# A change to a kernel

A Trainium2 kernel in Tile. Each change is traced through the code before it is run; then its result is given, and at the end why.

## The inputs

From the reference program:

~~~python
D_MODEL = 1024
BATCH = 1
SEQ = 512
DEPTH = 1
HEAD_DIM = 64
MIX_WIDTH = D_MODEL
A_HEADS = (MIX_WIDTH // 2) // HEAD_DIM
A_KV_HEADS = 2
A_GROUP = A_HEADS // A_KV_HEADS
B_HEADS = (MIX_WIDTH // 2) // HEAD_DIM
WINDOW = 128
BLOCK = 128
D_FF = 4 * D_MODEL
EPS = 1e-6
A_Q_W = A_HEADS * HEAD_DIM
A_KV_W = A_KV_HEADS * HEAD_DIM
B_W = B_HEADS * HEAD_DIM
IN_SPLITS = tuple(np.cumsum([A_Q_W, A_KV_W, A_KV_W, B_W, B_W, B_W]).tolist())
IN_WIDTH = A_Q_W + 2 * A_KV_W + 3 * B_W + B_HEADS
GRID_W = 64
CTX_LEN = 256
MIX_WIDTH_2 = D_MODEL
POOL_WIDTH = MIX_WIDTH_2 // 2
N_POOL_GROUPS = 4
POOL_GROUP_DIM = POOL_WIDTH // N_POOL_GROUPS
POOL_WINDOWS = (2, 4, 8, 16)
ATTN_WIDTH = MIX_WIDTH_2 - POOL_WIDTH
N_HEADS = 8
HEAD_DIM_2 = ATTN_WIDTH // N_HEADS
NA_KH = 8
NA_KW = 16
NA_QB = 16
NA_KB = 32
NA_NCB = GRID_W // NA_QB
D_FF_2 = 4 * D_MODEL
N_MOD = 6
_drawn_inputs = setup_inputs
def setup_inputs(seed=0):
    out = dict(first_inputs(seed))
    for name, value in second_inputs(seed + 1).items():
        if name != "x":
            out[name + "_2"] = value
    return out
def setup_inputs(seed=0):
    import zlib
    import numpy as np
    out = dict(_drawn_inputs(seed))
    spreads = {}
    factors = {'attn_norm_g': 4.817,
     'q_norm_a': 8.0,
     'k_norm_a': 8.0,
     'q_norm_b': 8.0,
     'k_norm_b': 8.0,
     'mlp_norm_g': 3.333,
     'ctx_2': 3.126,
     'b_mod_2': 3.074,
     'g_pre_mix_2': 16.209,
     'g_post_mix_2': 26.472,
     'g_post_mlp_2': 25.096,
     'pool_scale_2': 23.256,
     'rpb_2': 200.0,
     'sink_logits': 60.426,
     'c_ctx_2': 3.772,
     'g_pre_mlp_2': 7.008}
    for name, (base, spread) in spreads.items():
        noise = np.random.default_rng([zlib.crc32(name.encode()), seed]).standard_normal(out[name].shape)
        drawn = base * np.exp(spread * noise) if base else spread * noise
        out[name] = __import__('jax').numpy.asarray(drawn.astype(out[name].dtype))
    for name, factor in factors.items():
        out[name] = (out[name] * factor).astype(out[name].dtype)
    return out
~~~

## The kernel

This version passes the check below. Parts that the changes do not touch are left out, as marked.

~~~python
import numpy as np
from contextlib import ExitStack, nullcontext
import concourse.bass as bass
import concourse.tile as tile
from concourse import mybir
from concourse.masks import make_identity
F32 = mybir.dt.float32
F32R = mybir.dt.float32r
AF = mybir.ActivationFunctionType
ALU = mybir.AluOpType
AX = mybir.AxisListType
PSUM = bass.MemoryType.PSUM
DRAM = bass.MemoryType.DRAM
P = 128
SEQ = 512
D = 1024
NT = SEQ // P
KC = D // P
FF = 4 * D
NJ = FF // P
# ... lines 21 to 28 left out
C_TRI = 384
# ... lines 30 to 34 left out
def shape_constants():
# ... lines 36 to 44 left out
    c[:, C_TRI:C_TRI + 896] = tri
    r = np.arange(P)
    used = r < 32
    m = r % 4
    for j, (a, val) in enumerate(((2, 1.0), (3, 1.0), (0, 1.0), (0, -1.0), (1, -1.0), (2, 1.0))):
        if j == 2:
            c[:, C_COEF + j] = used & ((m == 0) | (m == 1))
        elif j == 5:
            c[:, C_COEF + j] = used & ((m == 2) | (m == 3))
        else:
            c[:, C_COEF + j] = np.where(used & (m == a), val, 0.0)
    for g, w in enumerate(WINDOWS):
        lo = w // 2
        hi = w - 1 - lo
        t = np.arange(SEQ)
        cnt = np.clip(t + hi + 1, 0, SEQ) - np.clip(t - lo, 0, SEQ)
        ratio = (np.float32(w) / cnt.astype(np.float32)).astype(np.float32)
        c[:, C_EDGE + 16 * g:C_EDGE + 16 * g + 8] = ratio[:8]
        c[:, C_EDGE + 16 * g + 8:C_EDGE + 16 * g + 16] = ratio[-8:]
    for h in range(8):
        c[:, C_PSEL + h] = r // 4 == h
    for ty, n in enumerate((0, 1, 3)):
        i = np.arange(P) % 16
        qcol = 16 * n + i
        st = np.clip(qcol - 8, 0, 48)[:, None]
        kc = KC0[n] + np.arange(32)[None, :]
        ok = (kc >= st) & (kc < st + 16)
        c[:, C_NAM + 32 * ty:C_NAM + 32 * ty + 32] = np.where(ok, 0.0, -BIG)
    return c
RAWS = 2
KB = 3
C1 = 0
KPG = (1, 3)
NSP = 5
MORE = (0, 1)
EARLY = (2, 1)
A1 = (0, 1, 2)
XR = (3, 5, 7)
A2 = (0, 1, 5, 2, 6)
S2 = (5, 6, 7)
RB2 = 2
RBX = (1, 1)
KPS2 = (2, 0, 1, 3)
LOP = 0
OT = True
DT = False
QKB = 9
PARTS = 5
LA = 2
CA = 0.8
CB = 0.8
RA = (1.2, 1.5)
# ... lines 97 to 103 stand in the diff
SQUARES = ("m1", "m2")
TURN = "vavp"
TURNA = "vvvp"
TURNB = "vvva"
def interleave(main, filler, ratio):
    owed = 0.0
    for c in main:
        owed += ratio * c
        while owed > 0:
            f = next(filler, None)
            if f is None:
                break
            owed -= f
    for _ in filler:
        pass
class Build:
    def __init__(self, tc, a, out):
        self.tc, self.nc, self.a, self.out = tc, tc.nc, a, out
        self.last_turn = None
    def ps(self, tag, name):
        banks = self.rings[tag]
        banks.append(banks.pop(0))
        return self.psum.tile([P, 512], F32, tag=f"bank{banks[-1]}", name=name)
    def banks(self, **rings):
        self.rings = {tag: list(banks) for tag, banks in rings.items()}
    def split(self, hi, lo, src, eng=None):
        self.nc.scalar.activation(out=hi, in_=src, func=AF.Copy)
        self.last_split = (eng or self.nc.vector).tensor_tensor(out=lo, in0=src, in1=hi.bitcast(F32), op=ALU.subtract)
    def mm3(self, out, lh, ll, rh, rl, start, stop):
        mm = self.nc.tensor.matmul
        mm(out=out, lhsT=lh, rhs=rh, start=start, stop=False)
        mm(out=out, lhsT=lh, rhs=rl, start=False, stop=False)
        self.last_mm = mm(out=out, lhsT=ll, rhs=rh, start=False, stop=stop)
    def raw(self, name):
        return self.wp.tile([P, 1024], F32, tag="raw", name=name, bufs=RAWS)
    def part(self, which, name, dt=F32R, shape=(P, 1024)):
        return self.wp.tile(list(shape), dt, tag=which, name=name, bufs=PARTS)
    def weights(self, name, srcs, a, b, gain=None, eng=None):
        return self.parts(name, self.fetch(name, srcs, a, b), a, b, gain, eng)
    def fetch(self, name, srcs, a, b, rv=None):
        rv = (self.raw(name) if rv is None else rv)[:, 0:a * b].rearrange("p (a b) -> p a b", a=a)
        for o, src in srcs:
            self.nc.sync.dma_start(out=rv[:, :, o:o + src.shape[2]], in_=src)
        return rv
    def parts(self, name, rv, a, b, gain=None, eng=None, own=None):
        vh = (own[0] if own else self.part("wh", name + "h"))[:, 0:a * b].rearrange("p (a b) -> p a b", a=a)
        vl = (own[1] if own else self.part("wl", name + "l"))[:, 0:a * b].rearrange("p (a b) -> p a b", a=a)
        if gain is None:
            self.split(vh, vl, rv, eng)
# ... lines 153 to 168 left out
    def kview(self, w, k0, nk, c0, nc_):
        return w[k0 * P:(k0 + nk) * P, c0:c0 + nc_].rearrange("(k p) e -> p k e", p=P)
    def rstd(self, ss, n, width, name, r=None):
# ... lines 172 to 174 left out
        nc.gpsimd.tensor_scalar(out=ss, in0=ss, scalar1=1.0 / width, scalar2=EPS, op0=ALU.mult, op1=ALU.add)
# ... lines 176 to 189 left out
    def mod_T(self, x, cols_, quads, t, name, r=None, tiles=None):
        nc = self.nc
        xr, vtag = tiles or (self.ep.tile([P, D], F32, tag="xr", name=name + "x", bufs=2), "v")
# ... lines 193 to 197 left out
        for qd in range(2):
            pt = self.turned(xr, qd, name)
            v = self.ep.tile([P, 4, P], F32, tag=vtag, name=f"{name}v{qd}", bufs=2 if vtag == "v" else MRAW)
            for j in range(4):
# ... lines 202 to 205 left out
                else:
                    nc.vector.tensor_scalar(out=v[:, j], in0=pt[:, j], scalar1=gain, scalar2=shift, op0=ALU.mult, op1=ALU.add)
# ... lines 208 to 219 left out
    def run(self):
        tc, nc, a = self.tc, self.nc, self.a
        with ExitStack() as es:
            self.psum = es.enter_context(tc.tile_pool(name="psum", bufs=1, space=PSUM))
# ... lines 224 to 228 left out
            self.wp = es.enter_context(tc.tile_pool(name="wp", bufs=1))
# ... lines 230 to 239 left out
            with ExitStack() as ph:
                self.banks(x=(0, 1), o=(2,), t=(3, 4, 7), s=(5, 6))
                self.attention_one(ph)
            with ExitStack() as both:
                self.xc = both.enter_context(tc.tile_pool(name="xc", bufs=1, reuse_waits="tile"))
                with ExitStack() as ph:
                    self.banks(a=A1, t=(3, 4))
                    self.xp = ph.enter_context(tc.tile_pool(name="xp", bufs=1, reuse_waits="tile"))
                    self.ep = ph.enter_context(tc.tile_pool(name="ep", bufs=2, reuse_waits="tile"))
                    hxT = self.dense_one()
                with ExitStack() as ph:
                    self.banks(x=(0, 1), o=(2,), t=(3, 4), s=(5, 6, 7))
                    self.attention_two(ph, hxT)
            with ExitStack() as ph:
                self.banks(a=A2, t=(3, 4))
                self.xp = ph.enter_context(tc.tile_pool(name="xp2", bufs=1, reuse_waits="tile"))
                self.dense_two()
    def attention_one(self, ph):
        tc, nc, a = self.tc, self.nc, self.a
        tp = ph.enter_context(tc.tile_pool(name="t1", bufs=2, reuse_waits="tile"))
        cst = a["consts"]
# ... lines 261 to 265 left out
        def prob(which, name, shape, dt=F32R):
            return tp.tile(shape, dt, tag="pt" + which, name=name, bufs=3)
# ... lines 268 to 274 left out
        def part_of(c, kp, rv=None):
# ... lines 276 to 279 left out
            return self.fetch(f"w{c}_{kp}", srcs, 2, o, rv), (2, o, g[:, 2 * kp:2 * kp + 2])
        def load(c):
            tiles = []
            for kp in range(4):
                rv, (n, w, gain) = part_of(c, kp)
                tiles.append(self.parts(f"w{c}_{kp}", rv, n, w, gain, nc.gpsimd if c > C1 and kp in KPG else None))
# ... lines 286 to 288 left out
        xin = [prob("hl"[t % 2], f"xin{t}", [P, D], F32) for t in range(NT)]
# ... lines 290 to 294 left out
        for kp in range(4):
            first.append(part_of(0, kp, None if kp < 2 else prob("hl"[kp % 2], f"w0r{kp}", [P, D], F32)))
# ... lines 297 to 301 left out
        r1 = const("r1", [P, NT])
# ... lines 303 to 313 left out
        nc.sync.dma_start(out=misc[:, 24:38], in_=cst[:, C_COEF:C_COEF + 14])
        for nm in ("q_norm_a", "q_norm_b"):
            nc.gpsimd.tensor_scalar(out=gn[nm], in0=gn[nm], scalar1=0.125, scalar2=0.0, op0=ALU.mult, op1=ALU.add)
        alibi0 = const("alibi0", [P, 256])
        nc.sync.dma_start(out=alibi0, in_=cst[:, C_ALIBI:C_ALIBI + 256])
# ... lines 319 to 321 left out
        nc.sync.dma_start(out=ctmp, in_=cst[:, C_CAUS:C_CAUS + P])
        nc.vector.tensor_copy(out=causal, in_=ctmp)
        nc.vector.tensor_copy(out=identr, in_=self.ident)
        zf = const("zf", [P, NT, 8])
        def project(c, finish):
            n = sum(w for _, w in segs[c])
# ... lines 328 to 331 left out
            def part(t, kp):
                if kp == 0:
                    accs[t] = self.ps("x", f"pj{c}_{t}")
# ... lines 335 to 342 left out
            def close(t):
                s = tp.tile([P, 392], F32, tag="pj", name=f"pjs{c}_{t}", bufs=2)
# ... lines 345 to 348 left out
            turns = range(NT)
# ... lines 350 to 372 left out
            for t in turns:
# ... lines 374 to 376 left out
                if t == NT - 2 and c + 1 < len(segs):
                    yield from load(c + 1)
        def head_norm(s, nh, name):
# ... lines 380 to 383 left out
            nc.vector.tensor_reduce(out=ss[:, 0:nh], in_=sq[:, 0:w].rearrange("p (h d) -> p h d", h=nh), axis=AX.X, op=ALU.add)
# ... lines 385 to 402 left out
                nc.vector.tensor_copy(out=dl[other, cols], in_=dl[me, cols].bitcast(F32))
        def v_tiles(name):
            return [tp.tile([P, NT, P], F32R, tag="v", name=f"{name}{x}", bufs=8) for x in "hl"]
        class Pairs:
            def __init__(me, names):
                me.names, me.banks, me.n = names, {}, 0
            def put(me, t, srcs):
                for i, src in enumerate(srcs):
                    bank = i // 2
                    if t % 2 == 0 and i % 2 == 0:
                        me.banks[bank] = self.ps("t", f"{me.names}{t}_{bank}")
                    o = (i % 2) * 256 + (t % 2) * P
                    nc.tensor.transpose(out=me.banks[bank][0:src.shape[1], o:o + P], in_=src, identity=self.ident)
            def get(me, i):
                return me.banks[i // 2][:, (i % 2) * 256:(i % 2) * 256 + 256]
        qa = self.quad("qa").rearrange("p a b c -> p (a b) c")
        qa = [qa[:, h, :] for h in range(8)]
        ka = [(qk_tile(f"kah{g_}"), qk_tile(f"kal{g_}")) for g_ in range(2)]
        va = [v_tiles(f"va{g_}") for g_ in range(2)]
        def project_a(i):
            pa = Pairs(f"ta{i}")
            def finish(t, s):
                if i == 0:
                    nc.vector.tensor_tensor(out=zf[:, t, :], in0=s[:, 384:392], in1=bfor, op=ALU.add)
                qn = head_norm(s, 5, f"a{i}{t}")
                self.split(va[i][0][:, t, 0:64], va[i][1][:, t, 0:64], s[:, 320:384])
                pa.put(t, [qn[:, 0:P], qn[:, P:2 * P], qn[:, 2 * P:2 * P + 64]])
                if t % 2 == 1:
                    cols = slice((t - 1) * P, (t + 1) * P)
                    for h in range(4):
                        put_q(qa[4 * i + h], pa.get(h // 2), gn["q_norm_a"], h % 2, cols)
                    put_k(*ka[i], pa.get(2), gn["k_norm_a"], 0, cols, True)
            yield from project(i, finish)
        def project_b(i, out):
            q, k = [[qk_tile(f"{x}b{i}{y}") for y in "hl"] for x in "qk"]
            v = v_tiles(f"vb{i}")
            pb = Pairs(f"tb{i}")
            def finish(t, s):
                qn = head_norm(s, 4, f"b{i}{t}")
                self.split(v[0][:, t, :], v[1][:, t, :], s[:, 256:384])
                pb.put(t, [qn[:, j * P:(j + 1) * P] for j in range(2)])
                if t % 2 == 1:
                    cols = slice((t - 1) * P, (t + 1) * P)
                    for x, (dst, gain) in enumerate(((q, gn["q_norm_b"]), (k, gn["k_norm_b"]))):
                        src = pb.get(x)
                        ac(out=dst[0][:, cols], in_=src, func=AF.Copy, scale=gain)
                        stt(out=dst[1][:, cols], in0=src, scalar=gain, in1=dst[0][:, cols].bitcast(F32), op0=ALU.mult, op1=ALU.subtract)
            yield from project(2 + i, finish)
            out[i] = (q, k, v)
# ... lines 452 to 461 stand in the diff
            ac(out=az, in_=az, func=AF.Ln, bias=1.0)
            stt(out=zf, in0=zf, scalar=0.0, in1=az, op0=ALU.min, op1=ALU.subtract)
            lfx = prob("l", "lfx", [P, NT, P], F32)
            lfh = prob("h", "lfh", [P, 2, NT, P])
            nc.gpsimd.memset(lfx, 0.0)
            for t in range(NT):
# ... lines 468 to 473 stand in the diff
                    mm(out=cps, lhsT=lfh[:, part, t, :], rhs=trir[:, 384 - 128 * t:896 - 128 * t],
                       start=(t == 0 and part == 0), stop=(t == NT - 1 and part == 1))
            chl = prob("l", "chl", [P, 2, SEQ])
            self.split(chl[:, 0], chl[:, 1], cps)
            for dst, o in ((bq, 0), (bk, 3)):
                tmp = tp.tile([P, SEQ], F32, tag="p", name=f"btmp{o}", bufs=3)
                nc.vector.tensor_scalar(out=tmp, in0=chl[:, 0].bitcast(F32), scalar1=coef[:, o:o + 1],
                                        scalar2=coef[:, o + 2:o + 3], op0=ALU.mult, op1=ALU.add)
                stt(out=dst, in0=chl[:, 1].bitcast(F32), scalar=coef[:, o + 1:o + 2], in1=tmp, op0=ALU.mult, op1=ALU.add)
        mixT = self.mixT = []
        def weighted(o, rows, terms):
            seq = []
            for c, vh, vl, rh, rl in terms:
                seq += [(c, vh, rh), (c, vh, rl), (c, vl, rh)]
            seq.append(seq.pop(2))
            for i, (c, l, r) in enumerate(seq):
                mm(out=o[0:64, c], lhsT=l[:, rows], rhs=r, start=(i == 0), stop=(i == len(seq) - 1))
        def mixed(o, quad, pair, u):
            cols = slice(u * 256, u * 256 + 256)
            for h in range(2):
                rows = slice(64 * h, 64 * h + 64)
                self.split(quad[rows, pair, 0, cols], quad[rows, pair, 1, cols], o[0:64, h * 256:h * 256 + 256])
        def attn_a(pairs):
            prs, pths, os_ = {}, {}, {}
            def scores(pair, n):
                kh, kl = ka[pair // 2]
                c0 = 128 if n == 0 else 0
                ks = slice(max(n - 1, 0) * P, (n + 1) * P)
                qs = slice(n * P, (n + 1) * P)
                s = self.ps("s", f"sa{pair}_{n}").rearrange("p (h k) -> p h k", h=2)
                m = self.small("m", f"ma{pair}_{n}")
                den = self.small("den", f"da{pair}_{n}")
                es_ = self.small("es", f"ea{pair}_{n}")
                pr = prs[pair, n] = tp.tile([P, 2, 256], F32, tag="p", name=f"p{pair}_{n}", bufs=3)
                for h in range(2):
                    hh = 2 * pair + h
                    mm(out=s[:, h, c0:256], lhsT=qa[hh][:, qs], rhs=kh[:, ks], start=True, stop=False)
                    mm(out=s[:, h, c0:256], lhsT=qa[hh][:, qs], rhs=kl[:, ks], start=False, stop=True)
                for h in range(2):
                    hh = 2 * pair + h
                    nc.vector.tensor_tensor_reduce(
                        out=s[:, h, c0:256], in0=s[:, h, c0:256], in1=tab[:, hh, c0:256], scale=1.0,
                        scalar=sink[:, hh:hh + 1], op0=ALU.add, op1=ALU.max, accum_out=m[:, h:h + 1])
                nc.vector.tensor_scalar(out=m[:, 2:4], in0=m[:, 0:2], scalar1=-1.0, scalar2=None, op0=ALU.mult)
                for h in range(2):
                    ac(out=pr[:, h, c0:256], in_=s[:, h, c0:256], func=AF.Exp, bias=m[:, 2 + h:3 + h], accum_out=den[:, h:h + 1])
                nc.vector.tensor_tensor(out=es_[:, 0:2], in0=sink[:, 2 * pair:2 * pair + 2], in1=m[:, 0:2], op=ALU.subtract)
                ac(out=es_[:, 0:2], in_=es_[:, 0:2], func=AF.Exp)
                nc.vector.tensor_tensor(out=den[:, 0:2], in0=den[:, 0:2], in1=es_[:, 0:2], op=ALU.add)
# ... lines 523 to 525 left out
            def turn(pair, n):
                u = n // 2
                if n % 2 == 0:
                    pths[pair, u] = prob("h", f"pah{pair}{u}", [P, 2, 4, P]), prob("l", f"pal{pair}{u}", [P, 2, 4, P])
                ph_, pl_ = pths[pair, u]
                pr = prs.pop((pair, n))
                tps = self.ps("t", f"ta{pair}_{n}").rearrange("p (h b q) -> p h b q", h=2, b=2)
# ... lines 533 to 550 left out
            units = [(pair, n) for pair in pairs for n in range(NT)]
# ... lines 552 to 564 left out
        def attn_b(pair, q, k, v):
# ... lines 566 to 573 left out
            def scores(u, h, tt):
# ... lines 575 to 577 left out
                s = self.ps("s", f"sb{pair}_{t}{h}")
# ... lines 579 to 582 left out
                m = self.small("m", f"mb{pair}_{t}{h}")
                den = self.small("den", f"db{pair}_{t}{h}")
                nc.vector.tensor_reduce(out=m[:, 0:1], in_=s[:, 0:n], axis=AX.X, op=ALU.max, negate=True)
                pr = prs[u, h, tt] = tp.tile([P, SEQ], F32, tag="p", name=f"pb{pair}_{t}{h}", bufs=3)
# ... lines 587 to 589 left out
            def turn(u, h, tt):
                t = 2 * u + tt
                n = (t + 1) * P
                if tt == 0:
                    if u == 1:
                        pths[u, h] = [prob(x, f"pb{x}{pair}{u}{h}", [P, 4, 256]) for x in "hl"]
                    elif h == 0:
                        both = [prob(x, f"pb{x}{pair}{u}", [P, 2, 2, 256]) for x in "hl"]
# ... lines 598 to 601 left out
                tps = self.ps("t", f"tb{pair}_{t}{h}")
# ... lines 603 to 622 left out
            for x in range(len(units) + LA + 1):
# ... lines 624 to 630 left out
                y -= 1
                if y >= 0 and y % 2 == 1:
                    u, h, _ = units[y]
                    values(u, h)
                    yield CB * 0.8
        for _ in project_a(0):
            pass
        tab = self.gp.tile([P, 8, 256], F32, tag="g", name="alibi")
        for h in range(8):
            ac(out=tab[:, h, :], in_=alibi0, func=AF.Copy, scale=-(2.0 ** -(h + 1)))
        mixT.append(self.quad("mixT0"))
        b = {}
        gates()
        interleave(attn_a((0, 1)), project_a(1), RA[0])
        interleave(attn_a((2, 3)), project_b(0, b), RA[1])
        mixT.append(self.quad("mixT1"))
        for i in range(4):
            interleave(attn_b(i, *b.pop(i)), project_b(i + 1, b) if i < 3 else iter(()), RB)
    def out_proj(self, w, mixT, evac, name):
        for half in range(2):
            self.token_major(f"{name}{half}", KC, lambda kp: self.weights(f"{name}w{half}{kp}", [(0, self.kview(w, 2 * kp, 2, half * 512, 512))], 2, 512),
                             lambda k: mixT[k // 4][:, k % 4], lambda t, acc: evac(half, t, acc), OT)
    def out_proj_rows(self, w, mixT, evac, name, kps):
        tiles = []
        both = self.ep.tile([P, 4, 2, SEQ], F32R, tag="xquad", name=name + "wx", bufs=1)
        for half in range(2):
            for kp in kps:
                n = f"{name}w{half}{kp}"
                srcs = [(0, self.kview(w, 2 * kp, 2, half * 512, 512))]
                i = len(tiles) - PARTS
                if i < 0:
                    own = None
                elif i < 2:
                    own = [both[:, 2 * i + x].rearrange("p a b -> p (a b)") for x in range(2)]
                else:
                    own = [self.ep.tile([P, 1024], F32R, tag=f"w{x}{i}", name=f"{n}{x}", bufs=1) for x in "hl"]
                rv = self.ep.tile([P, 1024], F32, tag="wraw", name=n + "r", bufs=2) if len(tiles) in XR else None
                tiles.append(self.parts(n, self.fetch(n, srcs, 2, 512, rv), 2, 512, own=own))
        turns = {}
        for t in range(NT):
            cols = slice(t * P, (t + 1) * P)
            for half in range(2):
                acc = self.ps("a", f"{name}{half}_{t}")
                for x, kp in enumerate(kps):
                    behind = turns.get(t - RB2) if (half, x) == RBX else None
                    with self.tc.issue_after(behind.ins) if behind else nullcontext():
                        wh, wl = tiles[half * 4 + x]
                        for i in range(2):
                            m = mixT[kp // 2][:, 2 * (kp % 2) + i]
# ... lines 680 to 686 stand in the diff
                accs[t] = self.ps("a", f"{name}_{t}")
            cols = slice(t * P, (t + 1) * P)
            for i in range(2):
                k = 2 * kp + i
                m = moving(k)
                self.mm3(accs[t], m[:, 0, cols], m[:, 1, cols], wh[:, i, :], wl[:, i, :], k == 0, k == nk - 1)
            if k == nk - 1:
                evac(t, accs[t])
        if in_turn:
            tiles = [weights(kp) for kp in range(nk // 2)]
            turns = {}
            for t in range(nt):
                for kp in range(nk // 2):
                    behind = turns.get(t - 2) if kp == KB else None
                    with self.tc.issue_after(behind.ins) if behind else nullcontext():
                        part(t, kp, *tiles[kp])
                turns[t], self.last_turn = self.last_turn, None
        else:
            for kp in range(nk // 2):
# ... lines 706 to 711 stand in the diff
        hq = {}
        def up(j):
            wh, wl = self.weights(f"{name}u{j}", [(0, self.kview(w1, 0, KC, j * P, P))], KC, P)
            acc = self.ps("s", f"{name}up{j}")
            nsp = 2 if j < NSP else 1
            w = SEQ // nsp
            if j % 4 == 0:
                hq[j // 4] = self.hquad(f"{name}hid{j // 4}")
            qd = hq[j // 4]
            for sp in range(nsp):
                cols = slice(sp * w, (sp + 1) * w)
                for k in range(KC):
                    hqd = hT[k // 4]
                    self.mm3(acc[:, cols], wh[:, k, :], wl[:, k, :], hqd[:, k % 4, 0, cols], hqd[:, k % 4, 1, cols], k == 0, k == KC - 1)
            r = self.ep.tile([P, SEQ], F32, tag="relu", name=f"{name}re{j}", bufs=2)
            s = self.ep.tile([P, SEQ], F32, tag="sqr", name=f"{name}sq{j}", bufs=2)
            ac(out=r, in_=acc, func=AF.Relu)
            nc.vector.scalar_tensor_tensor(out=s, in0=acc, scalar=0.0, in1=r, op0=ALU.max, op1=ALU.mult)
            self.split(qd[:, j % 4, 0, :], qd[:, j % 4, 1, :], s)
        s_banks = self.rings["s"]
        self.rings["s"] = s_banks + list(MORE)
        for g in range(NJ // G):
            for j in range(g * G, (g + 1) * G):
                if j == NSP:
                    self.rings["s"] = s_banks
# ... lines 737 to 748 stand in the diff
            return self.quad(name)
        return self.ep.tile([P, 4, 2, SEQ], F32R, tag="xquad", name=name, bufs=1)
    def mods(self):
        nc, a = self.nc, self.a
        ac = nc.scalar.activation
        ep = self.ep
        sc = ep.tile([P, 2, KC], F32, tag="silu", name="silu_c", bufs=1)
        se = ep.tile([P, 2, KC], F32, tag="silue", name="silu_e", bufs=1)
        nc.gpsimd.dma_start(out=sc[:, 0, :], in_=a["c_2"][0].rearrange("(k p) -> p k", p=P))
        nc.gpsimd.dma_start(out=sc[:, 1, :], in_=a["c_ctx_2"].rearrange("(k p) -> p k", p=P))
        ac(out=se, in_=sc, func=AF.Exp, scale=-1.0)
        nc.vector.tensor_scalar(out=se, in0=se, scalar1=1.0, scalar2=None, op0=ALU.add)
        nc.vector.reciprocal(out=se, in_=se)
        nc.vector.tensor_tensor(out=sc, in0=sc, in1=se, op=ALU.mult)
        ones = ep.tile([P, P], F32R, tag="ones", name="ones", bufs=1)
        nc.vector.tensor_scalar(out=ones, in0=self.ident, scalar1=0.0, scalar2=1.0, op0=ALU.mult, op1=ALU.add)
        todo = {0: [(0, None, 1), (1, None, 7)], 1: [(0, "g_pre_mix_2", 0), (1, "g_pre_mix_2", 6)], 2: [(0, "g_post_mix_2", 2)],
                3: [(0, None, 4)], 4: [(0, "g_pre_mlp_2", 3)], 5: [(0, "g_post_mlp_2", 5)]}
        yield
        for cb in range(6):
            accs = [ep.tile([P, D], F32, tag=f"macc{s}", name=f"macc{cb}{s}", bufs=1) for s, _, _ in todo[cb]]
            for k in range(KC):
                rw = ep.tile([P, D], F32, tag="mraw", name=f"mod{cb}{k}", bufs=2)
                nc.sync.dma_start(out=rw, in_=a["w_mod_2"][0, k * P:(k + 1) * P, cb * D:(cb + 1) * D])
                for s in range(len(accs)):
                    if k == 0:
                        with self.tc.issue_after(self.turned_in.ins) if cb == 0 else nullcontext():
                            nc.vector.tensor_scalar(out=accs[s], in0=rw, scalar1=sc[:, s, k:k + 1], scalar2=None, op0=ALU.mult)
                    else:
                        nc.vector.scalar_tensor_tensor(out=accs[s], in0=rw, scalar=sc[:, s, k:k + 1], in1=accs[s],
                                                       op0=ALU.mult, op1=ALU.add)
                yield
            for _ in range(MLAG):
                yield
            behind = self.last_mm
            for (s, gname, dst) in todo[cb]:
                ah = self.part("wh", f"mh{cb}{s}")
                al = self.part("wl", f"ml{cb}{s}")
                self.split(ah, al, accs[s])
                row = ep.tile([P, D], F32, tag="xr", name=f"mrow{cb}{s}", bufs=2)[0:1, :]
                nc.gpsimd.dma_start(out=row, in_=a["b_mod_2"][:, cb * D:(cb + 1) * D])
                for hf in range(2):
                    pt = self.ps("t", f"mp{cb}{s}{hf}")
                    cols = slice(hf * 512, hf * 512 + 512)
                    with self.tc.issue_after(behind.ins):
                        nc.tensor.matmul(out=pt, lhsT=ones, rhs=ah[:, cols], start=True, stop=False)
                    nc.tensor.matmul(out=pt, lhsT=ones, rhs=al[:, cols], start=False, stop=True)
                    nc.vector.tensor_tensor(out=row[:, cols], in0=pt[0:1, :], in1=row[:, cols], op=ALU.add)
                if gname:
                    gr = ep.tile([P, D], F32, tag="xr", name=f"grow{cb}{s}", bufs=2)[0:1, :]
                    nc.gpsimd.dma_start(out=gr, in_=a[gname])
                    nc.vector.scalar_tensor_tensor(out=row, in0=row, scalar=(1.0 if cb in (1, 4) else 0.0),
                                                   in1=gr, op0=ALU.add, op1=ALU.mult)
                nc.gpsimd.dma_start(out=self.modrows[dst:dst + 1, :], in_=row)
                yield
    def row(self, dst, r):
        self.nc.gpsimd.dma_start(out=dst, in_=self.modrows[r, :].partition_broadcast(P))
    def dense_one(self):
        nc, a = self.nc, self.a
        ac = nc.scalar.activation
        x = [self.xp.tile([P, D], F32, tag=f"x{t}", name=f"xa{t}") for t in range(NT)]
        for t in range(NT):
            nc.gpsimd.dma_start(out=x[t], in_=a["x"][0, t * P:(t + 1) * P, :])
        g = self.gp.tile([P, 2, D], F32, tag="g", name="g_mlp")
        nc.gpsimd.dma_start(out=g[:, 0, :], in_=a["mlp_norm_g"].partition_broadcast(P))
        hT = [self.quad(f"hT{i}") for i in range(2)]
        r2 = self.xc.tile([P, NT], F32, name="r2")
        def evac1(half, t, acc):
            cols = slice(half * 512, half * 512 + 512)
            nc.vector.tensor_tensor(out=x[t][:, cols], in0=acc, in1=x[t][:, cols], op=ALU.add)
            xg = self.ep.tile([P, D], F32, tag="xr", name=f"xg{half}{t}", bufs=2)
            (nc.vector if half else nc.gpsimd).tensor_tensor(out=xg[:, cols], in0=x[t][:, cols], in1=g[:, 0, cols], op=ALU.mult)
            self.split_T(xg, hT, t, f"n2_{t}", (half,))
            if half == 1:
                self.inv_rms(x[t], r2, t, f"r2_{t}", self.ep.tile([P, D], F32, tag="xr", name=f"xs{t}", bufs=2))
                nc.gpsimd.tensor_tensor(out=r2[:, t:t + 1], in0=r2[:, t:t + 1], in1=r2[:, t:t + 1], op=ALU.mult)
        self.out_proj(a["w_out"], self.mixT, evac1, "o1")
        self.turned_in = self.last_split
        self.banks(a=(0, 1, 2), t=(3, 4), s=(5, 6, 7))
        self.kc = self.xc.tile([P, 4, 2, 256], F32R, name="kc")
# ... lines 829 to 841 stand in the diff
                for t in range(2):
# ... lines 843 to 850 stand in the diff
            cols = slice(half * 512, half * 512 + 512)
            nc.vector.scalar_tensor_tensor(out=x[t][:, cols], in0=acc, scalar=r2[:, t:t + 1], in1=x[t][:, cols],
                                           op0=ALU.mult, op1=ALU.add)
            if grp == NJ // 8 - 1 and half == 1:
                if t == 0:
                    gx.append(self.columns("g_mod1", (0, 1)))
                    hxT.extend(self.quad(f"hxT{i}") for i in range(2))
                nc.gpsimd.dma_start(out=self.xspill[t * P:(t + 1) * P, :], in_=x[t])
                self.mod_T(x[t], gx[0], hxT, t, f"n3_{t}")
        self.mlp(hT, a["w_up"], a["w_down"], evac2, extra, "m1")
        w_in = a["w_in_2"][0]
        hc = hcq[0]
        for i in range(4):
            wh, wl = self.weights(f"wkc{i}", [(0, self.kview(w_in, 0, KC, 1024 + i * P, P))], KC, P)
            acc = self.ps("s", f"kc{i}")
            for k in range(KC):
                self.mm3(acc[:, 0:256], wh[:, k, :], wl[:, k, :], hc[:, k, 0, :], hc[:, k, 1, :], k == 0, k == KC - 1)
            self.split(self.kc[:, i, 0], self.kc[:, i, 1], acc[:, 0:256])
        self.early = {(kind, 0): self.weights_two(kind, 0) for kind in EARLY}
        self.token_major("vc", KC, lambda kp: self.weights(f"wvc{kp}", [(0, self.kview(w_in, 2 * kp, 2, 1536, 512))], 2, 512),
                         lambda k: hc[:, k], lambda t, acc: self.split(self.vc[:, t, 0], self.vc[:, t, 1], acc), False, 2)
        return hxT
    def weights_two(self, kind, i):
        return self.weights(f"w2{kind}_{i}", [(0, self.kview(self.a["w_in_2"][0], 0, KC, kind * 512 + i * P, P))], KC, P)
    def attention_two(self, ph, hxT):
        tc, nc, a = self.tc, self.nc, self.a
        tp = ph.enter_context(tc.tile_pool(name="t2", bufs=2, reuse_waits="tile"))
        cst = a["consts"]
        ac = nc.scalar.activation
        mm = nc.tensor.matmul
        w_in = a["w_in_2"][0]
        def const(name, shape, dt=F32):
            return tp.tile(shape, dt, name=name, tag=name, bufs=1)
        def prob(which, name, shape):
            return tp.tile(shape, F32R, tag="pt" + which, name=name, bufs=3)
        mixT = [self.quad(f"mixU{i}") for i in range(2)]
        self.mixT = mixT
        rp = const("rp", [P, 64])
        nc.gpsimd.memset(rp, 0.0)
        nc.gpsimd.dma_start(out=rp[0:120, 16:47], in_=a["rpb_2"][0].rearrange("h r c -> (h r) c"))
        nc.gpsimd.dma_start(out=self.rpbpad, in_=rp)
        nam = const("nam", [P, 3, 32])
        nc.gpsimd.dma_start(out=nam, in_=cst[:, C_NAM:C_NAM + 96].rearrange("p (y c) -> p y c", y=3))
        misc = const("misc2", [P, 68])
        psc = misc[:, 0:4]
        edge = misc[:, 4:68]
        nc.gpsimd.dma_start(out=psc, in_=a["pool_scale_2"][0].rearrange("(g p) -> p g", p=P))
        nc.gpsimd.dma_start(out=edge, in_=cst[:, C_EDGE:C_EDGE + 64])
        def project(kind, i, accs):
            wh, wl = self.early.pop((kind, i), None) or self.weights_two(kind, i)
            acc = self.ps("x", f"x2{kind}_{i}")
# ... lines 902 to 911 left out
        def prep(i, out):
# ... lines 913 to 918 left out
            G = self.raw(f"G{i}").rearrange("p (h r c) -> p h r c", h=2, r=8)
            rpt = self.rpbpad
            for h in range(2):
                src = bass.AP(tensor=rpt.tensor, offset=rpt.offset + (2 * i + h) * 960, ap=[[64, 8], [1, 16], [1, 512]])
                nc.gpsimd.dma_start(out=G[:, h].rearrange("p r c -> p (r c)"), in_=src)
# ... lines 924 to 927 left out
            for h in range(2):
                for y in range(3):
                    o = -KOFF[y]
                    nc.gpsimd.tensor_tensor(out=tb[:, h, y], in0=G[:, h, ::-1, o:o + 32][:, :, ::-1],
                                            in1=nam[:, y, :].unsqueeze(1).to_broadcast([P, 8, 32]), op=ALU.add)
# ... lines 933 to 953 left out
        def attn(i, qT, kT, kcT, v, tb):
            vh, vl, ch, cl = v
            pths, ptls, prs = {}, {}, {}
            def scores(u, h, nn):
# ... lines 958 to 966 left out
                nc.vector.tensor_tensor_reduce(
                    out=s[:, 0:256], in0=s[:, 0:256], in1=tb[:, h, KTYPE[n]].rearrange("p r c -> p (r c)"), scale=1.0,
                    scalar=-BIG, op0=ALU.add, op1=ALU.max, accum_out=m[:, 0:1])
# ... lines 970 to 975 left out
            def turn(u, h, nn):
                n = 2 * u + nn
                if nn == 0:
                    pths[u, h], ptls[u, h] = prob("h", f"nph{i}{u}{h}", [P, 4, 2, P]), prob("l", f"npl{i}{u}{h}", [P, 4, 2, P])
# ... lines 980 to 1014 left out
            for x in range(len(units) + LA + 1):
# ... lines 1016 to 1023 left out
                if 0 <= y and y % 2 == 1:
                    u, h, _ = units[y]
# ... lines 1026 to 1029 left out
        def pool(g):
# ... lines 1031 to 1043 left out
            for st in range(g + 1):
# ... lines 1045 to 1048 left out
                nc.gpsimd.tensor_tensor(out=nxt[:, l:h], in0=cur[:, l - a0:h - a0], in1=cur[:, l - a1:h - a1], op=ALU.add)
# ... lines 1050 to 1069 left out
        for _ in prep(0, r):
            pass
# ... lines 1072 to 1074 left out
    def mlp_seven(self, hT, w1, w2, hidx, Y, rbufs, extra, sizes, name, sums=None):
# ... lines 1076 to 1079 left out
        ep = self.ep
# ... lines 1081 to 1089 left out
        def up(j, i, seven):
            wh, wl = self.weights(f"{name}u{j}", [(0, self.kview(w1, 0, KC, j * P, P))], KC, P)
# ... lines 1092 to 1119 left out
            tt(out=s1, in0=a21, in1=a22, op=ALU.add)
# ... lines 1121 to 1135 left out
        def times(g, n, o, b, evac, in_turn=False):
# ... lines 1137 to 1139 left out
            for q, tau in ([(q, tau) for tau in range(2) for q in range(nq)] if in_turn else [(q, tau) for q in range(nq) for tau in range(2)]):
# ... lines 1141 to 1145 left out
                if in_turn and q == nq - 1:
                    evac(tau, accs[tau])
            if not in_turn:
                for tau in range(2):
                    evac(tau, accs[tau])
        def down(g):
            def into(*ns):
                def evac(tau, acc):
                    for n, first in ns:
                        if g == 0 and first:
                            ac(out=Y[n][tau], in_=acc, func=AF.Copy)
                        else:
                            tt(out=Y[n][tau], in0=acc, in1=Y[n][tau], op=ALU.add)
                    extra()
                return evac
# ... lines 1161 to 1177 left out
        def joined():
            for out, p, q, op in ((7, 6, 7, ALU.add), (4, 7, 4, ALU.subtract), (3, 3, 5, ALU.add), (3, 6, 3, ALU.add), (5, 7, 5, ALU.add)):
                for tau in range(2):
                    tt(out=Y[out][tau], in0=Y[p][tau], in1=Y[q][tau], op=op)
        def last_plain(evac):
            for half in range(2):
                def evac_(t, acc):
                    evac(half, t, acc)
                j = first[-1]
                self.token_major(f"{name}d{half}", sizes[-1],
                                 lambda q: self.weights(f"{name}d{half}{q}", [(0, self.kview(w2, j + 2 * q, 2, half * 512, 512))], 2, 512),
                                 plain, evac_, half == 1)
        def last_seven(done, fetch_x):
# ... lines 1191 to 1194 left out
            def evac1(tau, acc):
                ac(out=p1[tau], in_=acc, func=AF.Copy)
                pt(out=Y[2][tau], in0=Y[2][tau], in1=p1[tau], op=ALU.add)
            def evac5(tau, acc):
                ac(out=p5[tau], in_=acc, func=AF.Copy)
                for n in (3, 5):
                    pt(out=Y[n][tau], in0=Y[n][tau], in1=p5[tau], op=ALU.add)
            def evac6(tau, acc):
                tt(out=u[tau], in0=acc, in1=p1[tau], op=ALU.add)
                pt(out=Y[3][tau], in0=Y[3][tau], in1=u[tau], op=ALU.add)
            def evac7(tau, acc):
                tt(out=c[tau], in0=acc, in1=u[tau], op=ALU.add)
                tt(out=Y[5][tau], in0=Y[5][tau], in1=c[tau], op=ALU.add)
                done(2 + tau, 1, True, Y[5][tau])
                pt(out=Y[4][tau], in0=Y[4][tau], in1=c[tau], op=ALU.add)
            def evac4(tau, acc):
                tt(out=Y[4][tau], in0=Y[4][tau], in1=acc, op=ALU.subtract)
                done(2 + tau, 0, False, Y[4][tau])
            def evac3(tau, acc):
                tt(out=Y[3][tau], in0=acc, in1=Y[3][tau], op=ALU.add)
                done(tau, 1, True, Y[3][tau])
            def evac2(tau, acc):
                tt(out=Y[2][tau], in0=acc, in1=Y[2][tau], op=ALU.add)
                done(tau, 0, False, Y[2][tau])
# ... lines 1219 to 1239 left out
        for g in range(len(sizes) - 1):
            for i in range(sizes[g]):
# ... lines 1242 to 1245 left out
                extra()
            down(g)
        def last_ups(seven, hook):
            joined()
            for i in range(sizes[-1]):
                up(first[-1] + i, i, seven)
                hook(i)
        return last_ups, last_plain, last_seven
    def squares(self, src, ss, second, name, tag="sqr", eng=None):
# ... lines 1255 to 1258 left out
        if not second:
            eng.tensor_scalar(out=ss[:, 0:1], in0=ss[:, 0:1], scalar1=1.0 / D, scalar2=EPS, op0=ALU.mult, op1=ALU.add)
            return None
        eng.tensor_scalar(out=ss[:, 1:2], in0=ss[:, 1:2], scalar1=1.0 / D, scalar2=ss[:, 0:1], op0=ALU.mult, op1=ALU.add)
        nc.gpsimd.tensor_tensor(out=ss[:, 2:3], in0=ss[:, 1:2], in1=self.nhalf[:, 0:1], op=ALU.pow)
        return ss[:, 2:3]
    def post(self, x, ys, r):
        for half in range(2):
            cols = slice(half * 512, half * 512 + 512)
            self.nc.vector.scalar_tensor_tensor(out=x[:, cols], in0=ys[half], scalar=r, in1=x[:, cols], op0=ALU.mult, op1=ALU.add)
            yield half, cols
    def dense_two(self):
        tc, nc, a = self.tc, self.nc, self.a
        y = [self.xp.tile([P, D], F32, tag=f"y{t}", name=f"y{t}") for t in range(NT)]
# ... lines 1273 to 1276 left out
        ssq = [self.small("ss", f"ssy{t}") for t in range(NT)]
        with ExitStack() as ph:
            self.ep = ph.enter_context(tc.tile_pool(name="ep2", bufs=2, reuse_waits="tile"))
            x = [self.ep.tile([P, D], F32, tag=f"x{t}", name=f"xb{t}", bufs=1) for t in range(NT)]
# ... lines 1281 to 1293 left out
        self.banks(a=(0, 1, 2, 3, 4), s=S2)
        with ExitStack() as ph:
            self.ep = ph.enter_context(tc.tile_pool(name="ep3", bufs=2, reuse_waits="tile"))
            hidx = self.ep.tile([P, 7168], F32R, tag="hidx", name="m2hidx", bufs=1)
            more = self.ep.tile([P, D], F32, tag="more", name="m2more", bufs=1)
            Y = {n: [b[:, h * 512:h * 512 + 512] for h in range(2)]
                 for n, b in ((2, y[0]), (3, y[1]), (4, y[2]), (5, y[3]), (6, more), (7, gg[:, 0, :]))}
# ... lines 1301 to 1304 left out
            ss2 = [self.small("ss", f"ss2{t}") for t in range(NT)]
# ... lines 1306 to 1309 left out
            def done(t, half, first, z):
# ... lines 1311 to 1319 left out
            fetch_x(range(NT))
            def evac(half, t, acc):
                z = Y[((2, 3), (4, 5))[t // 2][half]][t % 2]
                nc.vector.tensor_tensor(out=z, in0=acc, in1=z, op=ALU.add)
                done(t, half, half == 0, z)
            last_plain(evac)
# ... lines 1326 to 1345 left out
~~~

## The check

Each version is built for the chip and then run in the instruction-level simulator with its race detector on. The run must end, and the outputs must be finite and agree with the reference within bounds. A version can fail by a data race, a semaphore race, a deadlock, NaN or inf, wrong values, a read of memory that it has not written, or a refusal by the build. The simulator fills memory that was never written with NaN and refuses most reads of bytes that still belong to an earlier tile. Tile gives a tile its slot at its first write; tiles of one tag take their slots in the order in which the code first writes them, while other ready work may be reordered; a deadlock over slots is found when the kernel is built. The race detector takes semaphore waits and drains, with what follows from them, as order. Queue order serves between TensorE's matmuls and transposes, except in the row-tile case below; on another engine it does not order a compute instruction's write after an earlier compute instruction's read, whatever the distance. It also counts as data races, when nothing orders them, two engines on one PSUM bank and 32-partition quadrant, reads included; two matmuls from different row tiles of one tiling mode into one bank and quadrant; and two Pool instructions in which different Q7 cores both read or both write the same 16 partitions, the cores being counted from each operand's start partition. A wait on an engine's compute instruction covers its earlier compute instructions. Most reads of SBUF or PSUM bytes last written under another tensor's name are refused, padding included.

## Change 1, to the kernel above

~~~diff
--- before.py
+++ after.py
@@ -97,7 +97,7 @@
 RB = 1.5
 PBUF = 3
 RATIO = 1.6
-MLAG = 4
+MLAG = 3
 MRAW = 4
 RB_2 = 6
 SIZES_2 = (8, 8, 8, 4, 4)
@@ -452,10 +452,6 @@
         bq = const("bq", [P, SEQ], F32R)
         bk = const("bk", [P, SEQ], F32R)
         def gates():
-            traw = prob("l", "traw", [P, 896], F32)
-            nc.sync.dma_start(out=traw, in_=cst[:, C_TRI:C_TRI + 896])
-            trir = prob("h", "trir", [P, 896])
-            nc.vector.tensor_copy(out=trir, in_=traw)
             az = const("az", [P, NT, 8])
             stt(out=az, in0=zf, scalar=-1.0, in1=zf, op0=ALU.mult, op1=ALU.max)
             ac(out=az, in_=az, func=AF.Exp, scale=-1.0)
@@ -468,6 +464,10 @@
                 nc.vector.tensor_copy(out=lfx[:, t, 0:32].rearrange("p (h r) -> p h r", r=4),
                                       in_=zf[:, t, :].unsqueeze(2).to_broadcast([P, 8, 4]))
             self.split(lfh[:, 0], lfh[:, 1], lfx)
+            traw = prob("l", "traw", [P, 896], F32)
+            nc.sync.dma_start(out=traw, in_=cst[:, C_TRI:C_TRI + 896])
+            trir = prob("h", "trir", [P, 896])
+            nc.vector.tensor_copy(out=trir, in_=traw)
             cps = self.ps("s", "cps")
             for t in range(NT):
                 for part in range(2):
@@ -680,7 +680,7 @@
                             self.mm3(acc, m[:, 0, cols], m[:, 1, cols], wh[:, i, :], wl[:, i, :], x == 0 and i == 0, x == 3 and i == 1)
                 evac(half, t, acc)
             turns[t], self.last_turn = self.last_turn, None
-    def token_major(self, name, nk, weights, moving, evac, in_turn, nt=NT):
+    def token_major(self, name, nk, weights, moving, evac, in_turn, nt=NT, hook=lambda: None):
         accs = {}
         def part(t, kp, wh, wl):
             if t not in accs:
@@ -706,6 +706,7 @@
                 wh, wl = weights(kp)
                 for t in range(nt):
                     part(t, kp, wh, wl)
+                hook()
     def mlp(self, hT, w1, w2, evac, extra, name, G=8):
         nc = self.nc
         ac = nc.scalar.activation
@@ -737,12 +738,10 @@
                 up(j)
                 extra(g)
             for half in range(2):
-                def evac_(t, acc):
-                    extra(g)
-                    evac(g, half, t, acc)
                 self.token_major(f"{name}d{g}{half}", G,
                                  lambda q: self.weights(f"{name}d{g}{half}{q}", [(0, self.kview(w2, g * G + 2 * q, 2, half * 512, 512))], 2, 512),
-                                 lambda i: hq[(g * G + i) // 4][:, i % 4], evac_, DT or (g == NJ // G - 1 and half == 1))
+                                 lambda i: hq[(g * G + i) // 4][:, i % 4], lambda t, acc: evac(g, half, t, acc),
+                                 DT or (g == NJ // G - 1 and half == 1), hook=lambda: extra(g))
     def hquad(self, name):
         self.nhq = getattr(self, "nhq", -1) + 1
         if self.nhq % 3 < 2:
@@ -829,13 +828,12 @@
         self.vc = self.xc.tile([P, 2, 2, 512], F32R, name="vc")
         gen = self.mods()
         hcq = []
-        seen = set()
+        calls = [0]
         def extra(grp):
-            next(gen, None)
-            if grp == 3 and 3 not in seen:
-                seen.add(3)
-                for _ in gen:
-                    pass
+            calls[0] += 1
+            for _ in range(1 + calls[0] % 2):
+                more = next(gen, "done") != "done"
+            if grp == 3 and not more and not hcq:
                 hcq.append(self.ep.tile([P, 8, 2, 256], F32R, tag="xquad", name="hcT", bufs=1))
                 hcT = [hcq[0][:, 0:4], hcq[0][:, 4:8]]
                 gc = self.columns("g_ctx", (6, 7))
@@ -843,8 +841,6 @@
                     cx = self.raw(f"ctx{t}")
                     nc.sync.dma_start(out=cx, in_=a["ctx_2"][0, t * P:(t + 1) * P, :])
                     self.mod_T(cx, gc, hcT, t, f"nc_{t}")
-            else:
-                next(gen, None)
         hxT = []
         gx = []
         def evac2(grp, half, t, acc):
~~~

### Trace

1. The hunks in order.
 - `MLAG` goes from 4 to 3: fewer empty yields in `mods()`.
 - `gates()`: `traw` (tag "ptl") and `trir` (tag "pth") move from before `lfx`/`lfh` to after the split of `lfx`.
 - `token_major` gains `hook`, called after each `kp` in the not-`in_turn` branch only.
 - `mlp`: `evac_`, which called `extra(g)` before each evacuation, goes. `extra(g)` becomes the hook.
 - `extra` in `dense_one`: a call counter gives two `next` on odd calls and one on even calls. The context block runs once `grp == 3`, the generator is done and `hcq` is empty. This moves tiles of "wh"/"wl", "mraw", "macc", "xr" and PSUM tag "t".

2. `gates()`. The "l" order becomes `lfx`, `traw`, `chl`, and the "h" order `lfh`, `trir`, each tag with `bufs=3`. `trir` is written by `nc.vector.tensor_copy(out=trir, in_=traw)` before the first `rhs=trir[...]`. `lfx` has no reader after the split. No tile is read before its write, and three "l" tiles fit three slots. Closed.

3. Does the generator finish in group 3? Its yields are 1 at the start, then 8 + 3 per `cb`, plus one per `todo` entry (2, 2, 1, 1, 1, 1): 1 + 66 + 8 = 75. Groups 0 to 2 give 8 ups and 4 + 4 hooks each, so 48 calls and 72 `next`. Call 49 makes 73 and 74, call 50 makes 75, and call 51 meets the end. At that call `grp` is 3 (j = 26), `more` is False and `hcq` is empty, so the block runs once. `more` is always bound, since the range is at least 1. The last `token_major` (group 3, half 1) is `in_turn` and calls no hook, which costs nothing as the work is done. `hcq[0]` exists before `hc = hcq[0]`. Closed.

4. Where do the new positions put the "wh"/"wl" tiles of `mods()`? `next` 1 is the setup, 2 to 9 are k = 0..7 of `cb` 0, and 10 to 12 are the three lag yields. 13 makes `mh00`/`ml00`, and 14 makes `mh01`/`ml01`. After c calls the count is c + ceil(c/2). The eight ups of group 0 therefore reach 12. Call 9 is the hook after `kp` 0 of group 0, half 0. It is odd, so it runs `next` 13 and 14: both pairs are created there.
 The "wh" order in this `token_major` is therefore kp0, `mh00`, `mh01`, kp1, kp2, kp3: six tiles, with `bufs=PARTS` and `PARTS = 5`.

5. Can one of the first five be released before kp3 is written? The accumulators decide. `self.banks(a=(0, 1, 2), t=(3, 4), s=(5, 6, 7))` gives ring "a" three banks, while `nt` is 4. `banks.append(banks.pop(0))` and `banks[-1]` put `accs[0]` on bank 0, `accs[1]` on 1, `accs[2]` on 2, and `accs[3]` on bank 0 again. The pool has `bufs=1`, so the first write of `accs[3]`, in part(3, 0), waits for the release of `accs[0]`. That release needs `evac(0, ...)`, which runs at `k == nk - 1`, in part(0, 3), which reads the kp3 weights.

6. Would that alone stop the kernel before the change? There, kp0 to kp3 take four of five slots. Parts of t = 0, 1, 2 can be scheduled for all four `kp`, `accs[0]` is evacuated, and part(3, 0) then starts. The old `extra(g)` ran inside `evac_`, when kp3 had already been fetched and split in code order, so tiles of `mods()` came after kp3 in the ring. No cycle arises there, and the count of 4 accumulators on 3 banks agrees with the passing code.

7. Can `mh00` or `mh01` be freed early in the new order, since their data do not depend on `accs[3]`? Their readers are `nc.tensor.matmul(out=pt, lhsT=ones, rhs=ah[:, cols], start=True, stop=False)` under `with self.tc.issue_after(behind.ins)`. `behind = self.last_mm` is taken in `next` 13, in the hook after part(3, 0). `mm3` sets `last_mm` at each call, so `behind` is the last matmul of part(3, 0), on `accs[3]`. Both entries of `cb` 0 use this same `behind`. The edge makes the reading matmul follow part(3, 0) on TensorE, whatever the scheduler would prefer.

8. The holders of the five "wh" slots when kp3 is due:
 - kp0: read by part(3, 0), which waits for bank 0.
 - `mh00` and `mh01`: read by matmuls ordered behind part(3, 0).
 - kp1 and kp2: read by part(3, 1) and part(3, 2). They follow part(3, 0) because they accumulate into `accs[3]`.

 The sixth tile, kp3, finds no slot. Its first write is the split's activation into `vh`. Without it part(0, 3) cannot run, `accs[0]` is not evacuated, bank 0 is not freed, and part(3, 0) cannot start. The cycle is kp3 slot → part(3, 0) → bank 0 → part(0, 3) → kp3 slot. The "wl" ring holds the same six and closes the same way.

9. Can reordering escape it? Tiles of one tag are first written in code order, so kp3 cannot take a slot ahead of `mh00` or `mh01`. The bank of `accs[3]` is fixed by its tag, and no other bank can serve. Taking the splits of `mh00` later does not help, since kp3 must follow them. Earlier tiles of the ring, from the ups, can all be released, but that yields five slots only. With one `mods()` pair inside a `token_major` the count would be five and fit; two before kp3 do not.

10. Remaining places. The lambdas for `evac` and `hook` read `g` and `half` in the same trip, so late binding is harmless. `MLAG` affects only counts; with the new call rate it places `next` 13 in that hook. `self.turned_in` guards only a vector op behind an earlier split. The context block in call 51 uses `self.raw` and `mod_T` between ups; part of `mod_T` is left out, and nothing printed there is met before group 0.

11. Weighing. The only fault found is the slot cycle in group 0, half 0, and it follows from fixed counts: six tiles, five slots, four accumulators, three banks and the edge from `behind`. It does not depend on timing. The scheduler has to place these slots while the kernel is built, so the forecast is a deadlock reported at build, before any value is computed.

Verdict before the run: it deadlocks (chance of passing: 4 in 100).

### Result

The version deadlocked.

~~~text
DeadlockException: Deadlock detected!
Tile mrow10_4211 (needed by I-4212, InstDMACopy from kernel.py::788) is waiting for a slot of tag 'xr' of pool 'ep' (bufs=2); all of that tag's slots are held by mrow00_3887, mrow01_3902.
Tile m1d00_3_3876 (needed by I-3877, InstMatmult from kernel.py::134) is waiting for a slot of tag 'bank0' of pool 'psum' (bufs=1); all of that tag's slots are held by m1d00_0_3855.
Tile m1d003h_3989 (needed by I-3991, InstActivation from kernel.py::130) is waiting for a slot of tag 'wh' of pool 'wp' (bufs=5); all of that tag's slots are held by m1d000h_3851, m1d001h_3915, m1d002h_3951, mh00_3883, mh01_3898.
Tile m1d011_4067 (needed by I-4068, InstDMACopy from kernel.py::146) is waiting for a slot of tag 'raw' of pool 'wp' (bufs=2); all of that tag's slots are held by m1d003_3987, m1d010_4025.
Tile macc20_4317 (needed by I-4320, InstTensorScalarPtr from kernel.py::775) is waiting for a slot of tag 'macc0' of pool 'ep' (bufs=1); all of that tag's slots are held by macc10_3943.
Tile mod22_4361 (needed by I-4362, InstDMACopy from kernel.py::771) is waiting for a slot of tag 'mraw' of pool 'ep' (bufs=2); all of that tag's slots are held by mod20_4318, mod21_4321.
If the tiles on a line above must be live at the same time, raise bufs= for their tag or give some of them another tag.
  line 1339, in kernel: build(nc, arrays)
  line 1330, in build: with tile.TileContext(nc, schedule_with_timeline_sim=True) as tc:
~~~

## Trying a fix

Steps 4, 5, 7 and 8 found it: `m1d003h` waits for "wh", held by `m1d000h`, `m1d001h`, `m1d002h`, `mh00` and `mh01`, while `m1d00_3` waits for `bank0` from `m1d00_0`. A repair must keep one pair out of that hook; `MLAG` places both without enlarging SBUF.

~~~diff
--- before.py
+++ after.py
@@ -98,5 +98,5 @@
 PBUF = 3
 RATIO = 1.6
-MLAG = 3
+MLAG = 2
 MRAW = 4
 RB_2 = 6
~~~

`mh00` now falls in call 8, after the last up of group 0, and `mh01` in call 9; `behind` is a matmul of that up, so neither waits for `accs[3]`. Later pairs fall in calls 16, 17, 24, 31, 39 and 46: at most one before any kp3, five tiles in five slots. The 69 yields end before group 3, so the context block runs at call 49. Left-out lines of `mod_T` and `columns` remain the risk. Chance of passing: 84 in 100.

The patched version passed the check.

The run confirms that the build no longer deadlocks and the outputs agree; the patched version was not run on a chip. The patch cures the cycle by count, and also by a `behind` that is now taken before part(3, 0); the run does not separate the two. It gives up one more lag yield in each `cb`. "A repair must keep one pair out of that hook" is too strong: by the code, taking `behind = self.last_mm` before the lag loop would also break the cycle, untested. No other printed place needs mending.

## Why change 1 failed

The rule comes from the check's text and the code: slots of a tag go in code order, and a slot or bank is freed only after its last reader. A tile whose reader must run before a blocked matmul can start must therefore find a slot among those that the blocked matmul does not keep. Before the change, `evac_` called `extra` at the evacuations, after all four weight tiles of the `token_major` had been placed.

On a chip. The build stops while the instructions are being ordered, so no program exists and nothing reaches a chip.

The trace in hindsight. Steps 4, 5, 7 and 8 decided it and hold: the ninth call, the accumulator on bank 0, the `behind` edge and the five held tiles. The count of 75 yields, and of 12 `next` calls after eight ups, recomputes. The "wl" half of step 8 is not in the message, but follows from the code, since each pair takes one tile of both tags. Step 2's opinion of `gates()` is borne out: the patched version passed with the same `gates()`. Step 10 named `mod_T` as partly left out; the verdict did not rest on it.

To carry over. When a change moves calls that allocate from a shared tag between the weight fetches of one accumulation, list the tag's tiles in code order, count them against `bufs`, and check whether each holder's reader waits in any way, such as through a PSUM bank, an accumulation or an `issue_after` edge, on the tile that finds no slot.
